# Sample-row accumulator set-up in the output transpose stage: PE transposes, PSUM evacuation, an SBUF-to-SBUF copy, and the matmuls that follow

A Trainium2 kernel in raw Bass, reviewed for correctness before it was run.

## The reference

~~~python
import jax, jax.numpy as jnp
from jax import lax
import numpy as np
D_MODEL = 2048
BATCH = 1
SEQ = 256
DEPTH = 1
DEC_BATCH = 8
DEC_SEQ = 1
PAST_LEN = 2048
PAGE_SIZE = 128
N_MEM = 256
CHUNK = 128
GMLP_GROUPS = 6
GMLP_GROUP_DIM = 128
GMLP_WIDTH = GMLP_GROUPS * GMLP_GROUP_DIM
POOL_WINDOWS = (2, 4, 8, 16)
POOL_GROUPS = len(POOL_WINDOWS)
POOL_GROUP_DIM = 192
POOL_WIDTH = POOL_GROUPS * POOL_GROUP_DIM
POOL_STATE = max(POOL_WINDOWS) - 1
XA_HEADS = 4
XA_HEAD_DIM = 128
XA_WIDTH = XA_HEADS * XA_HEAD_DIM
N_BRANCHES = 3
IN_WIDTH = 2 * GMLP_WIDTH + POOL_WIDTH + XA_WIDTH + N_BRANCHES * D_MODEL
SPLITS = (GMLP_WIDTH, 2 * GMLP_WIDTH, 2 * GMLP_WIDTH + POOL_WIDTH,
          2 * GMLP_WIDTH + POOL_WIDTH + XA_WIDTH)
N_EXPERT_GROUPS = 4
EXPERTS_PER_GROUP = 8
N_EXPERTS = N_EXPERT_GROUPS * EXPERTS_PER_GROUP
TOP_K = 2
D_EXPERT = 512
EPS = 1e-6
kernel_name = "hybrid_gmlp_pool_memxattn_hmoe_step"
def rmsnorm(x, g):
    xf = x.astype(jnp.float32)
    y = xf * lax.rsqrt(jnp.mean(xf * xf, axis=-1, keepdims=True) + EPS)
    return (y * g.astype(jnp.float32)).astype(x.dtype)
def layernorm(x, g, b):
    xf = x.astype(jnp.float32)
    mu = jnp.mean(xf, axis=-1, keepdims=True)
    xc = xf - mu
    var = jnp.mean(xc * xc, axis=-1, keepdims=True)
    return (xc * lax.rsqrt(var + EPS) * g.astype(jnp.float32) + b.astype(jnp.float32)).astype(x.dtype)
def chunk_spatial_gate(u, v, w_s, b_s):
    bsz, L, _ = v.shape
    n_chunks = -(-L // CHUNK)
    pad = n_chunks * CHUNK - L
    vp = jnp.pad(v, ((0, 0), (0, pad), (0, 0))).reshape(bsz, n_chunks, CHUNK, GMLP_GROUPS, GMLP_GROUP_DIM)
    mask = jnp.tril(jnp.ones((CHUNK, CHUNK), dtype=bool))
    w = jnp.where(mask, w_s, 0).astype(v.dtype)
    mixed = jnp.einsum('gij,bcjgh->bcigh', w, vp) + b_s.T.astype(v.dtype)[None, None, :, :, None]
    mixed = mixed.reshape(bsz, n_chunks * CHUNK, GMLP_WIDTH)[:, :L]
    return u * mixed
def multi_scale_pool(p_ext, n_prefix, w_pool, pool_scale):
    T = p_ext.shape[1]
    pf = p_ext.astype(jnp.float32)
    cs = jnp.concatenate([jnp.zeros_like(pf[:, :1]), jnp.cumsum(pf, axis=1)], axis=1)
    t = jnp.arange(T)
    outs = []
    for g, w in enumerate(POOL_WINDOWS):
        lo_c, hi_c = g * POOL_GROUP_DIM, (g + 1) * POOL_GROUP_DIM
        hi = cs[:, 1:, lo_c:hi_c]
        lo = jnp.pad(cs[:, :T + 1 - w, lo_c:hi_c], ((0, 0), (w - 1, 0), (0, 0)))
        cnt = jnp.minimum(t + 1, w).astype(jnp.float32)[None, :, None]
        diff = ((hi - lo) / cnt - pf[:, :, lo_c:hi_c])[:, n_prefix:].astype(p_ext.dtype)
        outs.append(jnp.einsum('blc,cd->bld', diff, w_pool[g]))
    return jnp.concatenate(outs, axis=-1) * pool_scale
def memory_kv(mem, g_mem, w_mkv):
    bsz, m, _ = mem.shape
    kv = rmsnorm(mem, g_mem) @ w_mkv
    k, v = jnp.split(kv, 2, axis=-1)
    return (k.reshape(bsz, m, XA_HEADS, XA_HEAD_DIM), v.reshape(bsz, m, XA_HEADS, XA_HEAD_DIM))
def memory_attention(q, k, v):
    bsz, L = q.shape[0], q.shape[1]
    s = jnp.einsum('blhd,bmhd->bhlm', q * (XA_HEAD_DIM ** -0.5), k.astype(q.dtype)).astype(jnp.float32)
    p = jax.nn.softmax(s, axis=-1).astype(q.dtype)
    o = jnp.einsum('bhlm,bmhd->blhd', p, v.astype(q.dtype))
    return o.reshape(bsz, L, XA_WIDTH)
def mixer_block(x, mem_k, mem_v, pool_prefix, g_mix, w_in, ln_v_g, ln_v_b, w_s, b_s,
                w_pool, pool_scale, w_br_a, w_br_b, w_br_c, w_o):
    bsz, L, _ = x.shape
    xn = rmsnorm(x, g_mix)
    z = xn @ w_in
    u_pre, v_pre, p_in, q, gate_pre = jnp.split(z, SPLITS, axis=-1)
    u = jax.nn.gelu(u_pre, approximate=False)
    v = layernorm(jax.nn.gelu(v_pre, approximate=False), ln_v_g, ln_v_b)
    br_a = chunk_spatial_gate(u, v, w_s, b_s)
    if pool_prefix is None:
        n_prefix, p_ext = 0, p_in
    else:
        n_prefix = pool_prefix.shape[1]
        p_ext = jnp.concatenate([pool_prefix.astype(p_in.dtype), p_in], axis=1)
    br_b = multi_scale_pool(p_ext, n_prefix, w_pool, pool_scale)
    br_c = memory_attention(q.reshape(bsz, L, XA_HEADS, XA_HEAD_DIM), mem_k, mem_v)
    gates = jax.nn.sigmoid(gate_pre.astype(jnp.float32)).astype(x.dtype).reshape(bsz, L, N_BRANCHES, D_MODEL)
    merged = (gates[:, :, 0] * (br_a @ w_br_a) + gates[:, :, 1] * (br_b @ w_br_b)
              + gates[:, :, 2] * (br_c @ w_br_c))
    return x + merged @ w_o, v, p_ext[:, -POOL_STATE:]
def hierarchical_moe(x, g_ffn, w_rg, b_rg, w_re, b_re, w_gate, w_up, w_down):
    bsz, L, _ = x.shape
    xn = rmsnorm(x, g_ffn).reshape(bsz * L, D_MODEL)
    g_logits = (xn @ w_rg).astype(jnp.float32) + b_rg.astype(jnp.float32)
    g_probs = jax.nn.softmax(g_logits, axis=-1)
    grp = jnp.argmax(g_logits, axis=-1)
    p_grp = jnp.take_along_axis(g_probs, grp[:, None], axis=-1)
    e_logits = jnp.einsum('nd,gde->nge', xn, w_re).astype(jnp.float32) + b_re.astype(jnp.float32)
    e_sel = jnp.take_along_axis(e_logits, grp[:, None, None], axis=1)[:, 0]
    top_v, top_i = lax.top_k(e_sel, TOP_K)
    top_w = jax.nn.softmax(top_v, axis=-1) * p_grp
    flat_idx = grp[:, None] * EXPERTS_PER_GROUP + top_i
    combine = jnp.sum(jax.nn.one_hot(flat_idx, N_EXPERTS, dtype=jnp.float32) * top_w[..., None], axis=1)
    combine = combine.reshape(-1, N_EXPERT_GROUPS, EXPERTS_PER_GROUP).astype(x.dtype)
    out = jnp.zeros_like(xn)
    for g in range(N_EXPERT_GROUPS):
        h = jax.nn.silu(jnp.einsum('nd,edf->nef', xn, w_gate[g])) * jnp.einsum('nd,edf->nef', xn, w_up[g])
        out = out + jnp.einsum('nef,efd->nd', h * combine[:, g, :, None], w_down[g])
    return x + out.reshape(bsz, L, D_MODEL)
def setup_inputs(seed: int = 0) -> dict:
    key = jax.random.key(seed)
    ks = iter(jax.random.split(key, 48))
    f32 = jnp.float32
    def nrm(shape, scale):
        return jax.random.normal(next(ks), shape, f32) * scale
    def gain(shape):
        return 1.0 + 0.05 * jax.random.normal(next(ks), shape, f32)
    G, E = N_EXPERT_GROUPS, EXPERTS_PER_GROUP
    return {
        "x_prompt": nrm((BATCH, SEQ, D_MODEL), 1.0),
        "x_sample": nrm((DEC_BATCH, DEC_SEQ, D_MODEL), 1.0),
        "mem_prompt": nrm((BATCH, N_MEM, D_MODEL), 1.0),
        "cache_mem_k": nrm((DEPTH, DEC_BATCH, N_MEM, XA_HEADS, XA_HEAD_DIM), 1.0),
        "cache_mem_v": nrm((DEPTH, DEC_BATCH, N_MEM, XA_HEADS, XA_HEAD_DIM), 1.0),
        "state_pool": nrm((DEPTH, DEC_BATCH, POOL_STATE, POOL_WIDTH), 1.0),
        "g_mix": gain((DEPTH, D_MODEL)),
        "w_in": nrm((DEPTH, D_MODEL, IN_WIDTH), D_MODEL ** -0.5),
        "ln_v_g": gain((DEPTH, GMLP_WIDTH)),
        "ln_v_b": nrm((DEPTH, GMLP_WIDTH), 0.02),
        "w_s": nrm((DEPTH, GMLP_GROUPS, CHUNK, CHUNK), CHUNK ** -0.5),
        "b_s": gain((DEPTH, GMLP_GROUPS, CHUNK)),
        "w_pool": nrm((DEPTH, POOL_GROUPS, POOL_GROUP_DIM, POOL_GROUP_DIM), POOL_GROUP_DIM ** -0.5),
        "pool_scale": gain((DEPTH, POOL_WIDTH)),
        "g_mem": gain((DEPTH, D_MODEL)),
        "w_mkv": nrm((DEPTH, D_MODEL, 2 * XA_WIDTH), D_MODEL ** -0.5),
        "w_br_a": nrm((DEPTH, GMLP_WIDTH, D_MODEL), GMLP_WIDTH ** -0.5),
        "w_br_b": nrm((DEPTH, POOL_WIDTH, D_MODEL), POOL_WIDTH ** -0.5),
        "w_br_c": nrm((DEPTH, XA_WIDTH, D_MODEL), XA_WIDTH ** -0.5),
        "w_o": nrm((DEPTH, D_MODEL, D_MODEL), D_MODEL ** -0.5),
        "g_ffn": gain((DEPTH, D_MODEL)),
        "w_rg": nrm((DEPTH, D_MODEL, G), D_MODEL ** -0.5),
        "b_rg": nrm((DEPTH, G), 0.01),
        "w_re": nrm((DEPTH, G, D_MODEL, E), D_MODEL ** -0.5),
        "b_re": nrm((DEPTH, G, E), 0.01),
        "w_gate": nrm((DEPTH, G, E, D_MODEL, D_EXPERT), D_MODEL ** -0.5),
        "w_up": nrm((DEPTH, G, E, D_MODEL, D_EXPERT), D_MODEL ** -0.5),
        "w_down": nrm((DEPTH, G, E, D_EXPERT, D_MODEL), D_EXPERT ** -0.5),
        "g_final": gain((D_MODEL,)),
    }
def reference(x_prompt, x_sample, mem_prompt, cache_mem_k, cache_mem_v, state_pool,
              g_mix, w_in, ln_v_g, ln_v_b, w_s, b_s, w_pool, pool_scale, g_mem, w_mkv,
              w_br_a, w_br_b, w_br_c, w_o, g_ffn, w_rg, b_rg, w_re, b_re,
              w_gate, w_up, w_down, g_final):
    h_p, h_s = x_prompt, x_sample
    mk_p, mv_p, ps_p, ps_s, gv_s = [], [], [], [], []
    for l in range(DEPTH):
        mix_w = (g_mix[l], w_in[l], ln_v_g[l], ln_v_b[l], w_s[l], b_s[l], w_pool[l], pool_scale[l],
                 w_br_a[l], w_br_b[l], w_br_c[l], w_o[l])
        ffn_w = (g_ffn[l], w_rg[l], b_rg[l], w_re[l], b_re[l], w_gate[l], w_up[l], w_down[l])
        k_p, v_p = memory_kv(mem_prompt, g_mem[l], w_mkv[l])
        h_p, _, pool_p = mixer_block(h_p, k_p, v_p, None, *mix_w)
        h_p = hierarchical_moe(h_p, *ffn_w)
        h_s, v_s, pool_s = mixer_block(h_s, cache_mem_k[l], cache_mem_v[l], state_pool[l], *mix_w)
        h_s = hierarchical_moe(h_s, *ffn_w)
        mk_p.append(k_p)
        mv_p.append(v_p)
        ps_p.append(pool_p)
        ps_s.append(pool_s)
        gv_s.append(v_s)
    y_prompt = rmsnorm(h_p, g_final)
    y_sample = rmsnorm(h_s, g_final)
    return (y_prompt, y_sample, jnp.stack(mk_p), jnp.stack(mv_p), jnp.stack(ps_p),
            jnp.stack(ps_s), jnp.stack(gv_s))
_drawn_inputs = setup_inputs
def setup_inputs(seed=0):
    import zlib
    import numpy as np
    out = dict(_drawn_inputs(seed))
    spreads = {}
    factors = {'ln_v_b': 2.935, 'b_re': 8.39}
    for name, (base, spread) in spreads.items():
        noise = np.random.default_rng([zlib.crc32(name.encode()), seed]).standard_normal(out[name].shape)
        drawn = base * np.exp(spread * noise) if base else spread * noise
        out[name] = __import__('jax').numpy.asarray(drawn.astype(out[name].dtype))
    for name, factor in factors.items():
        out[name] = (out[name] * factor).astype(out[name].dtype)
    return out
~~~

## The kernel before

This version passed the check below.

Parts that the change does not touch are left out, as marked.

~~~python
import concourse.bass as bass
from concourse import mybir
from contextlib import ExitStack
F32 = mybir.dt.float32
F32R = mybir.dt.float32r
I32 = mybir.dt.int32
ALU = mybir.AluOpType
ACT = mybir.ActivationFunctionType
AX = mybir.AxisListType
P = 128
D = 2048
KT = D // P
TP, TS = 256, 8
T = TP + TS
TILES = ((0, P), (P, P), (TP, TS))
NM = 256
NH, DH = 4, 128
GG = 6
BW = GG * P
PG = 192
WINDOWS = (2, 4, 8, 16)
NST = 15
PAD = 16
NG, NE = 4, 8
NX = NG * NE
DE = 512
EPS = 1e-6
SCALE = float(DH) ** -0.5
CAP = 32
EPR = 4
ROUNDS = NX // EPR
CHUNK = 4096
CC = CHUNK // KT
FAR = 10000.0
N_MKV, N_Z, N_GRP = 4, 22, 8
N_OUT = N_Z + 8 * N_GRP
POOL_LO = 10
PIECES = 2
LN_SQRT = 1
LO_AFTER_LOAD = ((), (), (), (14,), (), (15,), (), (16,), (), (17, 18, 19), (), (20,), (21,), (), (), ())
Z_COLS = (768, 1024, 1280, 2304, 2560, 1536, 1792, 2048, 0, 256, 512)
GATE_COL = 2816
Z_V, Z_Q, Z_P, Z_U, Z_G = 8, 14, 18, 24, 30
Z_O = Z_G + 6 * N_GRP
Z_END = Z_O + 16
ESLOTS = 8
EORDER = (4, 5, 7, 6, 1, 0, 3, 2)
EARLY = 5
CPR = 24
CREDIT = ESLOTS
# ... lines 51 to 55 left out
A_MEM = _span(8)
A_X = _span(9)
A_KT = _span(4)
A_WS = _span(2)
A_VN = _span(6)
A_QN = _span(1)
A_QB = _span(TS)
A_SC = [_span(1), _span(1)]
A_ST = _span(2)
A_SS = _span(1)
A_SP = _span(1)
A_HEAD = []
# ... lines 68 to 71 left out
A_PN = _span(2)
A_MX = _span(5)
A_PL = _span(6)
A_O = _span(KT)
A_LT = _span(1)
A_POS = _span(1)
A_E = _n
AUX = 5
JPR = 22
JOB_LATE, JOB_PW, JOB_H, JOB_NEXT, JOB_S = 8, 11, 12, 13, (14, 17, 20)
S0, G0 = 32, 64
ACC = ((0, P, 0, P), (0, P, P, P), (S0, S0 + TS, TP - S0, S0 + TS))
HRING = 4
ROWS_AT = (0, P, 3 * P)
GF_BANK = (0, 1, 5, 0)
def branch_kernel(nc, io, outs):
    (x_prompt, x_sample, x_cols, mem_prompt, cache_k, cache_v, state_pool, g_mix, w_in, ln_v_g, ln_v_b,
     w_s, b_s, w_pool, pool_scale, g_mem, w_mkv, w_br_a, w_br_b, w_br_c, w_o, g_ffn, w_rg, b_rg,
     w_re, b_re, expert_chunks, g_final) = io
    (y_prompt, y_sample, new_k, new_v, new_st_p, new_st_s, new_gv) = outs
    ctx = ExitStack()
    with ctx:
        def sb(name, n, dt=F32):
            return ctx.enter_context(nc.sbuf_tensor(name, [P, n], dt))
        def sem(name):
            return ctx.enter_context(nc.semaphore(name))
# ... lines 98 to 101 left out
        side = sb("side", 17456)
        ident = sb("ident", P)
        small = sb("small", 272)
        npass_i = sb("npass_i", 1, I32)
        bank = [ctx.enter_context(nc.psum_tensor(f"bank{i}", [P, 512], F32)) for i in range(8)]
# ... lines 107 to 254 left out
        hrow = x_all.rearrange("p (t j c) -> p t j c", t=3, j=KT)
        def acc(t, c0, c1):
            return acc2[:, t, c0:c1] if t < 2 else x[S0:S0 + TS, 2, c0:c1]
        gmixc, gmemc = view(small, 0, KT), view(small, 16, KT)
# ... lines 259 to 293 left out
        merge_step = sem("merge_step")
        sq_blk, h_var, h_sqrt, lgt_ready, rows_last = (
            sem("sq_blk"), sem("h_var"), sem("h_sqrt"), sem("lgt_ready"), sem("rows_last"))
        sv_ready, sv_done, lg_ready = sem("sv_ready"), sem("sv_done"), sem("lg_ready")
        raw_full = [sem("raw0_full"), sem("raw1_full")]
        hi_done, lo_done, lo_pool, br_split, x_step = (
            sem("hi_done"), sem("lo_done"), sem("lo_pool"), sem("br_split"), sem("x_step"))
        sp_step, gffnr_in, xcol_in = sem("sp_step"), sem("gffnr_in"), [sem("xcol0_in"), sem("xcol1_in")]
        lg_exp_in, lg_exp = sem("lg_exp_in"), sem("lg_exp")
        hg_ready, acc_ready, p_hot, x_zero = sem("hg_ready"), sem("acc_ready"), sem("p_hot"), sem("x_zero")
        tri_ok, sel_ready, np_ready = sem("tri_ok"), sem("sel_ready"), sem("np_ready")
        e_used, p_ready, p_step, silu_done, h_ready, y_ready = (
            sem("e_used"), sem("p_ready"), sem("p_step"), sem("silu_done"), sem("h_ready"), sem("y_ready"))
        sq_done, f_var, f_sqrt, f_rms = sem("sq_done"), sem("f_var"), sem("f_sqrt"), sem("f_rms")
        half_full, gf_ready, gf_done = sem("half_full"), sem("gf_ready"), sem("gf_done")
        y_final, ya_final, fin_ready, fin_sq, y_zero = (
            sem("y_final"), sem("ya_final"), sem("fin_ready"), sem("fin_sq"), sem("y_zero"))
        def raw_count(n, g=0):
            if n < N_Z:
                return 16 * (n // 2 + 1)
            if n < N_OUT:
                return g * 96 + (16 * (N_Z // 2) + (96 if n - N_Z >= 6 else 16 * ((n - N_Z) // 2 + 1)))
            return 16 * (N_Z // 2) + 96 * N_GRP + 16 * ((n - N_OUT) // 2 + 1)
        def lo_after(n, g=0):
            if n < POOL_LO:
                return lo_done, PIECES * (n + 1)
            if n < N_Z:
# ... lines 321 to 332 left out
        MKV_SLOT = (1, 0, 3, 2)
# ... lines 334 to 336 left out
        def early_load(sp, n):
            c0 = Z_COLS[n // 2] + n % 2 * P
            sp.dma_start(raw[n % 2], win_v[:, :, c0:c0 + P]).then_inc(raw_full[n % 2], 16)
        def gate_load(sp, g, u):
            b = u % 2
            src = win_v[:, :, bass.ds(g * CC + (GATE_COL + u // 2 * D + b * P), P)]
            sp.dma_start(raw[b], src).then_inc(raw_full[b], 16)
        def branch_load(sp, cols, b):
            sp.dma_start(raw[b][:, 0:6, :], bra_v[:, :, cols]).then_inc(raw_full[b], 16)
            sp.dma_start(raw[b][:, 6:12, :], brb_v[:, :, cols]).then_inc(raw_full[b], 16)
            sp.dma_start(raw[b][:, 12:16, :], brc_v[:, :, cols]).then_inc(raw_full[b], 16)
        block = ctx.enter_context(nc.Block())
        @block.sync
        def _(sp):
# ... lines 351 to 353 left out
            sp.dma_start(x[:, 0, :], x_prompt[0, 0:P, :]).then_inc(x_in, 16)
            sp.dma_start(x[:, 1, :], x_prompt[0, P:TP, :]).then_inc(x_in, 16)
            sp.wait_ge(x_zero, 1)
            sp.dma_start(x[0:TS, 2, :], x_sample[:, 0, :]).then_inc(x_in, 16)
# ... lines 358 to 376 left out
            def residual(k):
                sp.dma_start(hcol[:, k % HRING:k % HRING + 2, :], x_cols[:, k:k + 2, :]).then_inc(xcol_in[k // 2 % 2], 16)
            def expert_load(c, round_of):
                s = EORDER[c % ESLOTS]
# ... lines 381 to 429 left out
            for i in range(4):
                t, cols = i // 2, slice(i % 2 * 1024, (i % 2 + 1) * 1024)
                sp.wait_ge(y_final, i + 1)
                if i == 3:
                    sp.wait_ge(ya_final, 1)
                sp.dma_start(y_prompt[0, t * P:(t + 1) * P, cols], acc2[:, t, cols]).then_inc(y_out, 16)
            sp.wait_ge(y_final, 5)
            sp.wait_ge(ya_final, 2)
# ... lines 438 to 440 left out
        def _(pool):
            nc.gpsimd.memset(ident[:, :], 0.0).then_inc(pool_chain, 1)
            pool.wait_ge(pool_chain, 1)
            nc.gpsimd.affine_select(out=ident[:, :], in_=ident[:, :], compare_op=ALU.not_equal, fill=1.0, base=0,
# ... lines 445 to 465 left out
            nc.gpsimd.iota(rc, pattern=[[0, 4], [1, 16]], base=1, channel_multiplier=0,
                           allow_small_or_imprecise_dtypes=True).then_inc(rc_ok, 1)
            pool.wait_ge(const_in, 64)
            nc.gpsimd.affine_select(out=wsN, in_=wsN, compare_op=ALU.is_ge, fill=0.0, base=0,
# ... lines 470 to 528 left out
            nc.gpsimd.iota(cut2, pattern=[[1, NE]], base=2 - (NE - 1), channel_multiplier=0,
                           allow_small_or_imprecise_dtypes=True).then_inc(tri_ok, 1)
            nc.gpsimd.iota(cut1, pattern=[[1, NE]], base=1 - (NE - 1), channel_multiplier=0,
                           allow_small_or_imprecise_dtypes=True).then_inc(tri_ok, 1)
            nc.gpsimd.iota(cidx, pattern=[[1, CAP]], base=0, channel_multiplier=0,
                           allow_small_or_imprecise_dtypes=True).then_inc(tri_ok, 1)
            nc.gpsimd.iota(rev, pattern=[[-1, NE]], base=NE, channel_multiplier=0,
                           allow_small_or_imprecise_dtypes=True).then_inc(tri_ok, 1)
            nc.gpsimd.iota(thr, pattern=[[CAP, 9]], base=0, channel_multiplier=0,
                           allow_small_or_imprecise_dtypes=True).then_inc(tri_ok, 1)
            nc.gpsimd.memset(ones, 1.0).then_inc(pool_chain, 1)
            pool.wait_ge(pool_chain, 3)
            nc.gpsimd.affine_select(out=tri, in_=ones, compare_op=ALU.is_gt, fill=0.0, base=0,
                                    pattern=[[1, P]], channel_multiplier=-1).then_inc(tri_ok, 1)
            nc.gpsimd.memset(PwT, 0.0).then_inc(y_ready, 1)
            nc.gpsimd.affine_select(out=before_me, in_=ones[:, 0:NE * NE].rearrange("p (i j) -> p i j", i=NE),
                                    compare_op=ALU.is_gt, fill=0.0, base=0, pattern=[[1, NE], [-1, NE]],
                                    channel_multiplier=0).then_inc(tri_ok, 1)
        @block.scalar
        def _(act):
            with nc.allow_non_contiguous_dma(reason="per-channel gains, 64 bytes a partition"):
                act.dma_start(gmemc, g_mem[0].rearrange("(p j) -> p j", j=KT)).then_inc(gcol_in, 16)
                act.dma_start(gmixc, g_mix[0].rearrange("(p j) -> p j", j=KT)).then_inc(gcol_in, 16)
            chain = [0]
            def link(ins):
                chain[0] += 1
                ins.then_inc(act_chain, 1)
                act.wait_ge(act_chain, chain[0])
            act.wait_ge(ss_zero, 3)
            for t in range(2):
                act.wait_ge(mem_in[t], 16)
                link(nc.scalar.activation(trunk[:, 0:D], mem[:, t, :], ACT.Square, accum_out=ssm[:, t:t + 1]))
                act.wait_ge(mem_var, t + 1)
                nc.scalar.activation(rm[:, t:t + 1], ssm[:, t:t + 1], ACT.Sqrt).then_inc(mem_sqrt, 1)
            act.wait_ge(x_in, 48)
            for t, (_, n) in enumerate(TILES):
                link(nc.scalar.activation(trunk[0:n, 0:D], x[0:n, t, :], ACT.Square, accum_out=ssx[0:n, t:t + 1]))
            act.wait_ge(x_var, 1)
            nc.scalar.activation(rx, ssx, ACT.Sqrt).then_inc(x_sqrt, 1)
# ... lines 568 to 570 left out
            def split_hi(b, count, used):
                act.wait_ge(raw_full[b], count)
                act.wait_ge(*used)
                for p in range(PIECES):
                    js = slice(p * KT // PIECES, (p + 1) * KT // PIECES)
                    nc.scalar.activation(w_hi[b][:, js, :], raw[b][:, js, :], ACT.Copy).then_inc(hi_done, 1)
            def next_hi(n):
                k = n - Z_V + 2
                split_hi(k % 2, raw_count(k), (z_ready, n + 1))
            for n in range(Z_V):
# ... lines 581 to 583 left out
                dst = (kvK if c < 2 else kvV)[:, t, (c % 2) * CC:(c % 2 + 1) * CC]
                nc.scalar.activation(dst, ps[:, 0:CC], ACT.Copy).then_inc(z_done, 1)
            split_hi(1, raw_count(1), (z_ready, Z_V))
            for n in range(Z_V, Z_Q):
                next_hi(n)
                nc.scalar.activation(vT[:, n - Z_V, :], take_z(n)[:, 0:T], ACT.Gelu).then_inc(z_done, 1)
            for n in range(Z_Q, Z_P):
                next_hi(n)
                nc.scalar.activation(qT[:, n - Z_Q, :], take_z(n)[:, 0:T], ACT.Copy).then_inc(z_done, 1)
            for n in range(Z_P, Z_U):
                if n == Z_P + LN_SQRT:
                    act.wait_ge(ln_var, 1)
                    nc.scalar.activation(lvar, lvar, ACT.Sqrt).then_inc(ln_sqrt, 1)
                next_hi(n)
                nc.scalar.activation(pT[:, n - Z_P, PAD:PAD + T], take_z(n)[:, 0:T], ACT.Copy).then_inc(z_done, 1)
            def row_squares(k):
                act.wait_ge(aux_ready, A_O + k + 1)
                ps = bank[2 + (A_O + k) % AUX]
                for t, (_, n) in enumerate(TILES):
                    c0 = ROWS_AT[t]
                    nc.scalar.activation(sq_rows[0:n, t, :], ps[0:n, c0:c0 + P], ACT.Square, scale=D ** -0.5,
                                         accum_out=ssk[0:n, t, k:k + 1]).then_inc(sq_blk, 1)
            def exp_head(hd):
                act.wait_ge(negm_ready, hd + 1 + (hd > 1))
                if hd == 0:
                    act.wait_ge(kv_out, 64)
                ps = bank[2 + A_SC[hd] % AUX]
                for t in range(2):
                    ins = nc.scalar.activation(Pp[hd % 2][t],
                                               ps[:, t * NM:(t + 1) * NM], ACT.Exp, bias=negm[:, t:t + 1],
                                               scale=SCALE, accum_out=rs[:, t:t + 1])
                    if t == 0:
                        link(ins)
# ... lines 617 to 623 left out
            nc.scalar.activation(Ps[0:32, :], bank[2 + A_SS % AUX][0:32, 0:256], ACT.Exp, bias=snegm[0:32],
                                 scale=SCALE, accum_out=srs[0:32]).then_inc(exp_done, 1)
            take_u(Z_U)
            take_u(Z_U + 1)
# ... lines 628 to 641 left out
            act.wait_ge(gffnr_in, 16)
            for k in range(KT):
                if k + 2 < KT:
                    split_hi(k % 2, raw_count(N_OUT + k + 2), (z_ready, Z_O + k + 1))
                act.wait_ge(z_done, Z_O + k + 1)
                if k >= 2:
                    act.wait_ge(lg_ready, k - 1)
                nc.scalar.activation(hgT[:, k % 2, :], hcol[:, k % HRING, :], ACT.Copy, scale=gffnr[:, k:k + 1]).then_inc(hg_ready, 1)
                row_squares(k)
            act.wait_ge(h_var, 1)
            nc.scalar.activation(rh, ssh, ACT.Sqrt, bias=eps_col).then_inc(h_sqrt, 1)
            ps = bank[2 + (A_O + KT - 1) % AUX]
            nc.scalar.activation(x[0:TS, 2, D - P:D], ps[0:TS, 3 * P:4 * P], ACT.Copy)
            nc.scalar.activation(x[S0:S0 + TS, 2, D - P:D], ps[S0:S0 + TS, 2 * P:3 * P], ACT.Copy)
            nc.scalar.activation(x[:, 0:2, D - P:D], ps[:, 0:2 * P].rearrange("p (t c) -> p t c", t=2),
                                 ACT.Copy).then_inc(rows_last, 1)
            act.wait_ge(lg_exp_in, 1)
            nc.scalar.activation(r4[0], r4[0], ACT.Exp).then_inc(lg_exp, 1)
            act.wait_ge(z_ready, Z_END)
            for n in range(4):
                act.wait_ge(gf_ready, n + 1)
                nc.scalar.activation(gfin[:, n * 512:(n + 1) * 512], bank[GF_BANK[n]][:, :], ACT.Copy).then_inc(gf_done, 1)
            act.wait_ge(lg_exp_in, 2)
            nc.scalar.activation(r1[5], r1[5], ACT.Exp).then_inc(lg_exp, 1)
            for t in range(2):
                nc.scalar.activation(acc2[:, t, :], x[:, t, :], ACT.Copy).then_inc(acc_ready, 1)
            act.wait_ge(np_ready, 1)
            npass = act.value_load(npass_i[0:1, 0:1], min_val=1, max_val=9)
            with act.Fori(0, npass) as k:
                with act.Fori(0, ROUNDS) as r:
# ... lines 672 to 674 left out
                    for n in range(4):
                        act.wait_ge(e_used, it * CPR + (CREDIT + 18 + 2 * n))
                        if n == 3:
                            act.wait_ge(sq_done, it * 9 + 10)
                        nc.scalar.activation(y[:, n, :], bank[2 + n][:, :], ACT.Copy).then_inc(y_ready, 1)
                        if n == 0:
                            nc.scalar.activation(ssf[:, 2:3], eps_col, ACT.Sqrt)
                        for t, (p0, p1, _, _) in enumerate(ACC):
                            if n == 3:
                                break
                            q = 3 * n + t
                            act.wait_ge(aux_done, it * JPR + (A_E + JOB_S[n] + t + 1))
                            act.wait_ge(sq_done, it * 9 + (q + 1))
                            nc.scalar.activation(y[p0:p1, 3, :], acc(t, n * 512, (n + 1) * 512), ACT.Square,
                                                 scale=D ** -0.5, accum_out=ssh4[p0:p1, t, n:n + 1]).then_inc(sq_done, 1)
            act.wait_ge(f_var, 1)
            for t, (p0, p1, _, _) in enumerate(ACC):
                act.wait_ge(fin_ready, t + 1)
                nc.scalar.activation(y[p0:p1, t, :], bank[2 + t][p0:p1, :], ACT.Square, scale=D ** -0.5,
                                     accum_out=ssf[p0:p1, t:t + 1]).then_inc(fin_sq, 1)
                act.wait_ge(fin_sq, t + 1)
                nc.scalar.activation(rx[p0:p1, t:t + 1], ssf[p0:p1, t:t + 1], ACT.Sqrt,
                                     bias=ss_most[p0:p1, t:t + 1]).then_inc(f_sqrt, 1)
            act.wait_ge(f_rms, 2)
            nc.scalar.activation(acc2[:, 1, 1024:1536], acc2[:, 1, 1024:1536], ACT.Copy, scale=rx[:, 1:2]).then_inc(ya_final, 1)
            act.wait_ge(f_rms, 3)
            nc.scalar.activation(acc(2, 0, 1536), acc(2, 0, 1536), ACT.Copy, scale=rx[S0:S0 + TS, 2:3]).then_inc(ya_final, 1)
        @block.vector
        def _(dve):
# ... lines 704 to 711 left out
            V = nc.vector
# ... lines 713 to 728 left out
            def split_x(job, ins_of, hi, lo):
# ... lines 730 to 736 left out
                V.tensor_tensor(lo, p, hi, ALU.subtract).then_inc(aux_done, 1)
            def take_x4(job, q, t0):
                ps = take(job)
                if job > A_X + 1:
# ... lines 741 to 745 left out
            for t in range(2):
# ... lines 747 to 750 left out
                V.tensor_scalar(xs[:, t, :], mem[:, t, :], rm[:, t:t + 1], None, ALU.mult).then_inc(xs_ready, 1)
            def take_t4(job, dst, gain, q, t0):
                ps = take(job)
                V.tensor_tensor(dst[:, 4 * q:4 * q + 4, t0:t0 + P], ps[:, :].rearrange("p (j t) -> p j t", j=4),
# ... lines 755 to 828 left out
            def head_out(hd):
                ps = take(A_HEAD[hd])
                V.tensor_copy(PpT_flat[hd % 2], ps[:, :]).then_inc(aux_done, 1)
                ps = take(A_HEAD[hd] + 1)
                V.tensor_copy(brT[:, 12 + hd, 0:TP], ps[:, 0:TP]).then_inc(aux_done, 1)
            for b in range(TS):
                dve.wait_ge(cache_in[b % 2], 16 * (b // 2 + 1))
# ... lines 836 to 912 left out
            link(V.tensor_tensor(m8, ps[:, 0:GG * TS].rearrange("p (g t) -> p g t", g=GG),
                                 bs[:, :, 0:1].to_broadcast([P, GG, TS]), ALU.add))
            V.tensor_tensor(brT[:, 0:GG, TP:T], brT[:, 0:GG, TP:T], m8, ALU.mult).then_inc(aux_done, 1)
            for k in range(GG):
                ps = take(A_PL + k)
                V.tensor_scalar(brT[:, GG + k, :], ps[:, 0:T], pscale[:, k:k + 1], None, ALU.mult).then_inc(aux_done, 1)
            dve.wait_ge(sv_ready, 1)
            V.tensor_copy(brT[:, 12:16, TP:T], bank[7][:, 0:32].rearrange("p (h b) -> p h b", h=NH)).then_inc(sv_done, 1)
            split_lo(N_Z + 1)
            with dve.Fori(0, N_GRP) as g:
# ... lines 923 to 937 left out
                    V.tensor_tensor(gp[:, 0, :], gp[:, 3, :], gp[:, 2, :], ALU.add).then_inc(merge_step, 1)
                    dve.wait_ge(merge_step, g * 12 + (6 * b + 5))
                    if b == 0:
                        dve.wait_ge(br_split, 2)
                    V.tensor_copy(mg_hi_f[:, bass.ds(g * (2 * T) + b * T, T)], gp[:, 0, :]).then_inc(merge_step, 1)
                    dve.wait_ge(merge_step, g * 12 + (6 * b + 6))
                    V.tensor_tensor(mg_lo_f[:, bass.ds(g * (2 * T) + b * T, T)], gp[:, 0, :],
                                    mg_hi_f[:, bass.ds(g * (2 * T) + b * T, T)], ALU.subtract).then_inc(merged, 1)
            def take_rows(k):
                ps = take(A_O + k)
                dve.wait_ge(sq_blk, 3 * (k + 1))
                cols = slice(k * P, (k + 1) * P)
                V.tensor_copy(x[0:TS, 2, cols], ps[0:TS, 3 * P:4 * P])
                V.tensor_copy(x[S0:S0 + TS, 2, cols], ps[S0:S0 + TS, 2 * P:3 * P])
                V.tensor_copy(x[:, 0:2, cols], ps[:, 0:2 * P].rearrange("p (t c) -> p t c", t=2)).then_inc(aux_done, 1)
            for k in range(KT):
                dve.wait_ge(xcol_in[k // 2 % 2], 16 * (k // 4 + 1))
                dve.wait_ge(z_ready, Z_O + k + 1)
                V.tensor_tensor(hcol[:, k % HRING, :], hcol[:, k % HRING, :], bank[k % 2][:, 0:T], ALU.add).then_inc(z_done, 1)
                if k + 2 < KT:
                    split_lo(N_OUT + k + 2)
                if k < KT - 1:
                    take_rows(k)
            dve.wait_ge(lg_ready, KT)
            V.tensor_copy(lgT[0:36, :], bank[7][0:36, 0:T]).then_inc(lgt_ready, 1)
            dve.wait_ge(sq_blk, 3 * KT)
# ... lines 964 to 969 left out
            link(V.tensor_tensor(lg, ps[:, 0:3 * 36].rearrange("p (t c) -> p t c", t=3),
                                 rh.unsqueeze(2).to_broadcast([P, 3, 36]), ALU.mult))
            dve.wait_ge(rows_last, 1)
            dve.nop().then_inc(aux_done, 1)
            V.tensor_tensor(lg, lg, lgb.unsqueeze(1).to_broadcast([P, 3, 36]), ALU.add).then_inc(aux_done, 1)
# ... lines 975 to 997 left out
            link(V.tensor_tensor(t8, rank, cut2.unsqueeze(1).to_broadcast([P, 3, NE]), ALU.is_lt))
            for p1, t0, t1 in ((P, 0, 2), (TS, 2, 3)):
                n = t1 - t0
                hot = ohg[0:p1, t0:t1].unsqueeze(3).to_broadcast([p1, n, NG, NE])
# ... lines 1002 to 1041 left out
            link(V.tensor_tensor(esel, esel, e2, ALU.add))
            for p1, t0, t1 in ((P, 0, 2), (TS, 2, 3)):
                n = t1 - t0
                hot = ohg[0:p1, t0:t1].unsqueeze(3).to_broadcast([p1, n, NG, NE])
                V.tensor_tensor(comb[0:p1, t0:t1], hot, esel[0:p1, t0:t1].unsqueeze(2).to_broadcast([p1, n, NG, NE]),
                                ALU.mult).then_inc(sel_ready, 1)
            dve.wait_ge(sel_ready, 4)
# ... lines 1049 to 1053 left out
            npass = dve.value_load(npass_i[0:1, 0:1], min_val=1, max_val=9)
            with dve.Fori(0, npass) as k:
                with dve.Fori(0, ROUNDS) as r:
                    it = k * ROUNDS + r
                    def add(n, job):
                        for t, (p0, p1, _, _) in enumerate(ACC):
                            dve.wait_ge(aux_ready, it * JPR + (A_E + job + t + 1))
                            xv = acc(t, n * 512, (n + 1) * 512)
                            V.tensor_tensor(xv, xv, bank[7 - (job + t) % 2][p0:p1, :], ALU.add).then_inc(aux_done, 1)
                    for q in range(1, 8):
                        take_gather(q, it * JPR, q)
                    dve.wait_ge(acc_ready, 2)
                    for t, (p0, p1, _, _) in enumerate(ACC):
                        dve.wait_ge(aux_ready, it * JPR + (A_E + JOB_LATE + t + 1))
                        V.tensor_copy(acc(t, 3 * 512, D), bank[2 + t][p0:p1, :]).then_inc(aux_done, 1)
                    dve.wait_ge(aux_ready, it * JPR + (A_E + JOB_PW + 1))
                    V.tensor_copy(PwT, bank[7 - JOB_PW % 2][:, 0:T]).then_inc(aux_done, 1)
                    slot_hot(bass.ds(r * EPR + EPR, EPR), it + 2)
                    slot_weights(bass.ds(r * EPR + EPR, EPR))
                    dve.wait_ge(silu_done, it + 1)
                    dve.wait_ge(e_used, it * CPR + (CREDIT + 16))
                    V.tensor_tensor(h.rearrange("s j p -> s (j p)"), hs, bank[1][:, :], ALU.mult).then_inc(h_ready, 1)
                    dve.wait_ge(aux_ready, it * JPR + (A_E + JOB_H + 1))
                    V.tensor_copy(hT.rearrange("p j s -> p (j s)"), bank[7 - JOB_H % 2][:, :]).then_inc(aux_done, 1)
                    take_gather(0, it * JPR, JOB_NEXT)
# ... lines 1079 to 1086 left out
            V.tensor_scalar(ss_most, ss_most, EPS, None, ALU.add).then_inc(f_var, 1)
            dve.wait_ge(gf_done, 4)
            for t, (p0, p1, _, _) in enumerate(ACC):
                link(V.tensor_tensor(acc(t, 0, 1536), acc(t, 0, 1536), gfin[p0:p1, 0:1536], ALU.mult))
            def root(t):
                p0, p1, _, _ = ACC[t]
                dve.wait_ge(f_sqrt, t + 1)
                V.reciprocal(rx[p0:p1, t:t + 1], rx[p0:p1, t:t + 1]).then_inc(f_rms, 1)
                dve.wait_ge(f_rms, t + 1)
            def scale(t, c0, c1):
                return V.tensor_scalar(acc(t, c0, c1), acc(t, c0, c1), rx[:, t:t + 1], None, ALU.mult)
            def scale_last(t):
                p0, p1, _, _ = ACC[t]
                return V.scalar_tensor_tensor(out=acc(t, 1536, D), in0=bank[2 + t][p0:p1, :], scalar=rx[p0:p1, t:t + 1],
                                              in1=gfin[p0:p1, 1536:D], op0=ALU.mult, op1=ALU.mult)
            root(0)
            scale(0, 0, 1024).then_inc(y_final, 1)
            scale(0, 1024, 1536)
            scale_last(0).then_inc(y_final, 1)
            root(1)
            scale(1, 0, 1024).then_inc(y_final, 1)
            scale_last(1).then_inc(y_final, 1)
            root(2)
            scale_last(2).then_inc(y_final, 1)
        @block.tensor
        def _(pe):
            mm, tr = nc.tensor.matmul, nc.tensor.transpose
            def aux(job):
                if job >= AUX:
# ... lines 1116 to 1201 left out
            def sample_q(b):
                ps = aux(A_QB + b)
                mm(ps[:, :], ident[0:TS, b:b + 1].to_broadcast([TS, P]), qn[0:TS, :], start=True, stop=True).then_inc(aux_ready, 1)
            def scores(hd):
                ps = aux(A_SC[hd])
# ... lines 1207 to 1281 left out
            for t in range(2):
                for i in range(2):
                    ps, n = aux(A_MX + 2 * t + i), 4 - 2 * i
                    for g in range(n):
                        ins = mm(ps[:, g * P:(g + 1) * P], vN[:, t, (4 * i + g) * P:(4 * i + g + 1) * P], wsT[:, 4 * i + g, :],
                                 start=True, stop=True)
                    ins.then_inc(aux_ready, 1)
            sample_out(6)
            ps = aux(A_MX + 4)
            pe.wait_ge(dg_ready, 1)
            for g in range(GG):
                ins = mm(ps[:, g * TS:(g + 1) * TS], vN[0:TS, 2, g * P:(g + 1) * P], dg[0:TS, g, :], start=True, stop=True)
            ins.then_inc(aux_ready, 1)
            pe.wait_ge(diff_ready, 1)
            pe.wait_ge(pool_in, 128)
            for k in range(GG):
# ... lines 1298 to 1301 left out
                parts = (((0, P, lo, 0),), ((0, 64, lo, P), (64, P, hi, 0)), ((0, P, hi, 64),))[k % 3]
                for o0, o1, ins_of, c0 in parts:
                    for i, (kb, p0, p1) in enumerate(ins_of):
                        ins = mm(ps[o0:o1, 0:T], wp[p0:p1, kb, c0:c0 + o1 - o0], diff[p0:p1, kb, :], start=i == 0, stop=i == 1)
                ins.then_inc(aux_ready, 1)
            sample_out(7)
            pe.wait_ge(aux_done, A_PL + 6)
            pe.wait_ge(sv_done, 1)
            with pe.Fori(0, N_GRP) as g:
                for u in range(6):
                    pe.wait_ge(z_done, g * 6 + (Z_G + u - 1))
                    three_products(bank[u % 2], u % 2, xn_hi, xn_lo, 0, KT, lo_after(N_Z + u, g)).then_inc(z_ready, 1)
                pe.wait_ge(br_split, 2)
                for b in range(2):
                    pe.wait_ge(merged, g * 2 + (b + 1))
                    for i, (k0, k1) in enumerate(((0, 6), (6, 12), (12, 16))):
                        ins = three_products(bank[2 + 3 * b + i], b, br_hi, br_lo, k0, k1,
                                             lo_after(N_Z + 6 + b, g))
                    ins.then_inc(br_ready, 1)
            pe.wait_ge(merged, 2 * N_GRP)
            def out_rows(k):
                ps = aux(A_O + k)
                pe.wait_ge(z_done, Z_O + k + 1)
                for at, t0, cnt in ((0, 0, P), (P, P, P), (2 * P, TP - S0, S0 + TS), (3 * P, TP, TS)):
                    ins = tr(ps[0:cnt, at:at + P], hcol[:, k % HRING, t0:t0 + cnt], ident[:, :])
                ins.then_inc(aux_ready, 1)
            def logits(k):
                pe.wait_ge(hg_ready, k + 1)
                mm(bank[7][0:36, 0:T], wr[:, k, :], hgT[:, k % 2, :], start=k == 0, stop=k == KT - 1).then_inc(lg_ready, 1)
            def beside(k):
                def rows(j):
                    if k == 0 and j >= KT - 2:
                        pe.wait_ge(merged, 2 * N_GRP + j + 3 - KT)
                    if k and j == 8:
                        out_rows(k - 1)
                    if k and j == 12:
                        logits(k - 1)
# ... lines 1339 to 1348 left out
            pe.wait_ge(lgt_ready, 1)
            for t, (t0, cnt) in enumerate(TILES):
                ins = tr(ps[0:cnt, t * 36:(t + 1) * 36], lgT[0:36, t0:t0 + cnt], ident[0:36, 0:36])
            ins.then_inc(aux_ready, 1)
            pe.wait_ge(rows_last, 1)
            pe.wait_ge(aux_done, A_O + KT)
            pe.wait_ge(gfin_in, 16)
            def gain_rows(n):
                mm(bank[GF_BANK[n]][:, :], ident[:, G0:G0 + 1].to_broadcast([P, P]), x[:, 2, n * 512:(n + 1) * 512],
                   start=True, stop=True).then_inc(gf_ready, 1)
            gain_rows(0)
            gain_rows(1)
            for t, (_, _, _, cnt) in enumerate(ACC):
                mm(bank[2 + t][0:cnt, :], ident[:, 0:cnt], x[:, t, 3 * 512:D], start=True, stop=False)
            pe.wait_ge(aux_done, A_LT + 1)
            gain_rows(2)
            pe.wait_ge(sel_ready, 2)
            pe.wait_ge(tri_ok, 9)
            ps = aux(A_POS)
            mm(ps[:, 0:4 * NX], tri, sel4, start=True, stop=False)
            for u in range(3):
                ins = mm(ps[:, (u + 1) * NX:4 * NX].rearrange("p (t x) -> p t x", x=NX), ones,
                         self_[:, u, :].unsqueeze(1).to_broadcast([P, 3 - u, NX]), start=False, stop=u == 2)
            ins.then_inc(aux_ready, 1)
            pe.wait_ge(gf_done, 1)
            gain_rows(3)
            def gather(q, base, job):
                pe.wait_ge(aux_done, base + (A_E + job - 1))
                ps = bank[7 - job % 2]
                for jj in range(2):
                    for t in range(3):
                        ins = mm(ps[:, jj * P:(jj + 1) * P], hrow[:, t, 2 * q + jj, :], Prf[:, t, :],
                                 start=t == 0, stop=t == 2)
                ins.then_inc(aux_ready, 1)
            pe.wait_ge(p_step, 1)
            gather(0, 0, 0)
            pe.wait_ge(np_ready, 1)
            npass = pe.value_load(npass_i[0:1, 0:1], min_val=1, max_val=9)
            pe.wait_ge(aux_done, A_E + 1)
            pe.wait_ge(gf_done, 4)
            with pe.Fori(0, npass) as k:
                with pe.Fori(0, ROUNDS) as r:
# ... lines 1391 to 1394 left out
                    def scatter_late():
                        pe.wait_ge(y_ready, it * 4 + 1)
                        pe.wait_ge(y_zero, 1)
                        for t, (_, _, t0, cnt) in enumerate(ACC):
                            mm(bank[2 + t][0:cnt, :], PwT[:, t0:t0 + cnt], y[:, 3, :], start=False,
                               stop=True).then_inc(aux_ready, 1)
                    def last_columns(t):
                        cnt = ACC[t][3]
                        rows = acc2[:, t, 3 * 512:D] if t < 2 else x[:, 2, 3 * 512:D]
                        mm(bank[2 + t][0:cnt, :], ident[:, 0:cnt], rows, start=True, stop=False)
                    def scatter(n):
                        for t, (_, _, t0, cnt) in enumerate(ACC):
                            ps = eaux(JOB_S[n] + t)
                            if t == 0:
                                pe.wait_ge(y_ready, it * 4 + (n + 2))
                            mm(ps[0:cnt, :], PwT[:, t0:t0 + cnt], y[:, n, :], start=True, stop=True).then_inc(aux_ready, 1)
                    for c in range(CPR):
                        s = EORDER[c % ESLOTS]
# ... lines 1413 to 1448 left out
                        for jj in range(2):
                            if jj and c == CPR - 1:
                                last_columns(2)
                                pe.wait_ge(half_full, it * 16 + 16)
                            for e in range(EPR):
                                sl = slice(e * CAP, (e + 1) * CAP)
# ... lines 1455 to 1463 left out
            for t, (_, _, t0, cnt) in enumerate(ACC):
                mm(bank[2 + t][0:cnt, :], PwT[:, t0:t0 + cnt], y[:, 3, :], start=False, stop=True).then_inc(fin_ready, 1)
_INS = ["x_prompt", "x_sample", "x_cols", "mem_prompt", "cache_mem_k", "cache_mem_v", "state_pool", "g_mix", "w_in", "ln_v_g",
        "ln_v_b", "w_s", "b_s", "w_pool", "pool_scale", "g_mem", "w_mkv", "w_br_a", "w_br_b", "w_br_c", "w_o", "g_ffn",
        "w_rg", "b_rg", "w_re", "b_re", "expert_chunks", "g_final"]
_OUTS = [(1, 256, 2048), (8, 1, 2048), (1, 1, 256, 4, 128), (1, 1, 256, 4, 128), (1, 1, 15, 768), (1, 8, 15, 768),
# ... lines 1470 to 1484 left out
def kernel(**inputs):
# ... lines 1486 to 1492 left out
    for name in _INS:
        a = _np.ascontiguousarray(inputs[name])
        arrays[f"in_{name}"] = a
        ins.append(nc.dram_tensor(f"in_{name}", a.shape, mybir.dt.from_np(a.dtype), kind="ExternalInput").ap())
    for i, shape in enumerate(_OUTS):
        outs.append(nc.dram_tensor(f"out_{i}", shape, F32, kind="ExternalOutput").ap())
# ... lines 1499 to 1502 left out
~~~

## The change

The sample rows of the hidden state are needed twice in `x[:, 2, :]`: at partitions 0–7 for the MoE gather and at 32–39 as the accumulator. The earlier version transposed them twice per block and evacuated both copies from PSUM. This version transposes them once, into columns 2P:3P, and one DMA on the GpSimd queue makes the second copy after the last block. A new semaphore, `acc2_in`, holds back the PE and DVE work that needs the copied rows, which removes a transpose and a small copy from each of the sixteen blocks.

~~~diff
--- before.py
+++ after.py
@@ -81,9 +81,8 @@
 JOB_LATE, JOB_PW, JOB_H, JOB_NEXT, JOB_S = 8, 11, 12, 13, (14, 17, 20)
 S0, G0 = 32, 64
 ACC = ((0, P, 0, P), (0, P, P, P), (S0, S0 + TS, TP - S0, S0 + TS))
 HRING = 4
-ROWS_AT = (0, P, 3 * P)
 GF_BANK = (0, 1, 5, 0)
 def branch_kernel(nc, io, outs):
     (x_prompt, x_sample, x_cols, mem_prompt, cache_k, cache_v, state_pool, g_mix, w_in, ln_v_g, ln_v_b,
      w_s, b_s, w_pool, pool_scale, g_mem, w_mkv, w_br_a, w_br_b, w_br_c, w_o, g_ffn, w_rg, b_rg,
@@ -304,9 +303,9 @@
         tri_ok, sel_ready, np_ready = sem("tri_ok"), sem("sel_ready"), sem("np_ready")
         e_used, p_ready, p_step, silu_done, h_ready, y_ready = (
             sem("e_used"), sem("p_ready"), sem("p_step"), sem("silu_done"), sem("h_ready"), sem("y_ready"))
         sq_done, f_var, f_sqrt, f_rms = sem("sq_done"), sem("f_var"), sem("f_sqrt"), sem("f_rms")
-        half_full, gf_ready, gf_done = sem("half_full"), sem("gf_ready"), sem("gf_done")
+        half_full, gf_ready, gf_done, acc2_in = sem("half_full"), sem("gf_ready"), sem("gf_done"), sem("acc2_in")
         y_final, ya_final, fin_ready, fin_sq, y_zero = (
             sem("y_final"), sem("ya_final"), sem("fin_ready"), sem("fin_sq"), sem("y_zero"))
         def raw_count(n, g=0):
             if n < N_Z:
@@ -543,8 +542,10 @@
             nc.gpsimd.memset(PwT, 0.0).then_inc(y_ready, 1)
             nc.gpsimd.affine_select(out=before_me, in_=ones[:, 0:NE * NE].rearrange("p (i j) -> p i j", i=NE),
                                     compare_op=ALU.is_gt, fill=0.0, base=0, pattern=[[1, NE], [-1, NE]],
                                     channel_multiplier=0).then_inc(tri_ok, 1)
+            pool.wait_ge(rows_last, 1)
+            pool.dma_start(x[S0:S0 + TS, 2, :], x[0:TS, 2, :]).then_inc(acc2_in, 16)
         @block.scalar
         def _(act):
             with nc.allow_non_contiguous_dma(reason="per-channel gains, 64 bytes a partition"):
                 act.dma_start(gmemc, g_mem[0].rearrange("(p j) -> p j", j=KT)).then_inc(gcol_in, 16)
@@ -599,10 +600,9 @@
             def row_squares(k):
                 act.wait_ge(aux_ready, A_O + k + 1)
                 ps = bank[2 + (A_O + k) % AUX]
                 for t, (_, n) in enumerate(TILES):
-                    c0 = ROWS_AT[t]
-                    nc.scalar.activation(sq_rows[0:n, t, :], ps[0:n, c0:c0 + P], ACT.Square, scale=D ** -0.5,
+                    nc.scalar.activation(sq_rows[0:n, t, :], ps[0:n, t * P:(t + 1) * P], ACT.Square, scale=D ** -0.5,
                                          accum_out=ssk[0:n, t, k:k + 1]).then_inc(sq_blk, 1)
             def exp_head(hd):
                 act.wait_ge(negm_ready, hd + 1 + (hd > 1))
                 if hd == 0:
@@ -650,10 +650,9 @@
                 row_squares(k)
             act.wait_ge(h_var, 1)
             nc.scalar.activation(rh, ssh, ACT.Sqrt, bias=eps_col).then_inc(h_sqrt, 1)
             ps = bank[2 + (A_O + KT - 1) % AUX]
-            nc.scalar.activation(x[0:TS, 2, D - P:D], ps[0:TS, 3 * P:4 * P], ACT.Copy)
-            nc.scalar.activation(x[S0:S0 + TS, 2, D - P:D], ps[S0:S0 + TS, 2 * P:3 * P], ACT.Copy)
+            nc.scalar.activation(x[0:TS, 2, D - P:D], ps[0:TS, 2 * P:3 * P], ACT.Copy)
             nc.scalar.activation(x[:, 0:2, D - P:D], ps[:, 0:2 * P].rearrange("p (t c) -> p t c", t=2),
                                  ACT.Copy).then_inc(rows_last, 1)
             act.wait_ge(lg_exp_in, 1)
             nc.scalar.activation(r4[0], r4[0], ACT.Exp).then_inc(lg_exp, 1)
@@ -946,10 +945,9 @@
             def take_rows(k):
                 ps = take(A_O + k)
                 dve.wait_ge(sq_blk, 3 * (k + 1))
                 cols = slice(k * P, (k + 1) * P)
-                V.tensor_copy(x[0:TS, 2, cols], ps[0:TS, 3 * P:4 * P])
-                V.tensor_copy(x[S0:S0 + TS, 2, cols], ps[S0:S0 + TS, 2 * P:3 * P])
+                V.tensor_copy(x[0:TS, 2, cols], ps[0:TS, 2 * P:3 * P])
                 V.tensor_copy(x[:, 0:2, cols], ps[:, 0:2 * P].rearrange("p (t c) -> p t c", t=2)).then_inc(aux_done, 1)
             for k in range(KT):
                 dve.wait_ge(xcol_in[k // 2 % 2], 16 * (k // 4 + 1))
                 dve.wait_ge(z_ready, Z_O + k + 1)
@@ -1062,8 +1060,9 @@
                             V.tensor_tensor(xv, xv, bank[7 - (job + t) % 2][p0:p1, :], ALU.add).then_inc(aux_done, 1)
                     for q in range(1, 8):
                         take_gather(q, it * JPR, q)
                     dve.wait_ge(acc_ready, 2)
+                    dve.wait_ge(acc2_in, 16)
                     for t, (p0, p1, _, _) in enumerate(ACC):
                         dve.wait_ge(aux_ready, it * JPR + (A_E + JOB_LATE + t + 1))
                         V.tensor_copy(acc(t, 3 * 512, D), bank[2 + t][p0:p1, :]).then_inc(aux_done, 1)
                     dve.wait_ge(aux_ready, it * JPR + (A_E + JOB_PW + 1))
@@ -1321,10 +1320,10 @@
             pe.wait_ge(merged, 2 * N_GRP)
             def out_rows(k):
                 ps = aux(A_O + k)
                 pe.wait_ge(z_done, Z_O + k + 1)
-                for at, t0, cnt in ((0, 0, P), (P, P, P), (2 * P, TP - S0, S0 + TS), (3 * P, TP, TS)):
-                    ins = tr(ps[0:cnt, at:at + P], hcol[:, k % HRING, t0:t0 + cnt], ident[:, :])
+                for t, (t0, cnt) in enumerate(TILES):
+                    ins = tr(ps[0:cnt, t * P:(t + 1) * P], hcol[:, k % HRING, t0:t0 + cnt], ident[:, :])
                 ins.then_inc(aux_ready, 1)
             def logits(k):
                 pe.wait_ge(hg_ready, k + 1)
                 mm(bank[7][0:36, 0:T], wr[:, k, :], hgT[:, k % 2, :], start=k == 0, stop=k == KT - 1).then_inc(lg_ready, 1)
@@ -1357,10 +1356,10 @@
                 mm(bank[GF_BANK[n]][:, :], ident[:, G0:G0 + 1].to_broadcast([P, P]), x[:, 2, n * 512:(n + 1) * 512],
                    start=True, stop=True).then_inc(gf_ready, 1)
             gain_rows(0)
             gain_rows(1)
-            for t, (_, _, _, cnt) in enumerate(ACC):
-                mm(bank[2 + t][0:cnt, :], ident[:, 0:cnt], x[:, t, 3 * 512:D], start=True, stop=False)
+            for t in range(2):
+                mm(bank[2 + t][:, :], ident[:, :], x[:, t, 3 * 512:D], start=True, stop=False)
             pe.wait_ge(aux_done, A_LT + 1)
             gain_rows(2)
             pe.wait_ge(sel_ready, 2)
             pe.wait_ge(tri_ok, 9)
@@ -1371,8 +1370,10 @@
                          self_[:, u, :].unsqueeze(1).to_broadcast([P, 3 - u, NX]), start=False, stop=u == 2)
             ins.then_inc(aux_ready, 1)
             pe.wait_ge(gf_done, 1)
             gain_rows(3)
+            pe.wait_ge(acc2_in, 16)
+            mm(bank[4][0:S0 + TS, :], ident[:, 0:S0 + TS], x[:, 2, 3 * 512:D], start=True, stop=False)
             def gather(q, base, job):
                 pe.wait_ge(aux_done, base + (A_E + job - 1))
                 ps = bank[7 - job % 2]
                 for jj in range(2):
~~~

## The check

The check is the build for the chip, then a run in the instruction-level simulator with its race detector on. The run must end, and the outputs must be finite and agree with the reference within bounds. The ways it can end:

A. it passes
B. a data race: two accesses to the same memory (SBUF, PSUM or DRAM) that nothing orders, a PSUM bank conflict among them
C. a semaphore race: a wait that different increments can meet, or an increment or clear that is not ordered with a wait and can change what the wait sees
D. deadlock or hang: instructions wait on each other for ever, whether the build finds the cycle, the simulator stops, or the run times out
E. NaN or inf turns up in an output or on the way
F. wrong values: finite, but they differ from the reference by more than the check allows
G. a read of memory that was never written or still holds another tile's data, or an access out of bounds
H. the build refuses the kernel: no space, an operand or instruction that the hardware rules do not allow, or a check of the builder such as low-precision accumulation
I. the chip stops the program with an error

## The review, before the run

**Layout of the single transpose.** `out_rows` now writes `ps[0:cnt, t * P:(t + 1) * P]` for the three TILES. `row_squares` reads the same columns, and `take_rows` and the ACT copy of the last block read `ps[0:TS, 2 * P:3 * P]`. Writer and readers agree on 8 rows at columns 256–383. There is still one `aux_ready` per block, and `sq_blk` still rises by 3 per block. Safe.

**Source of the DMA.** The DMA reads `x[0:TS, 2, :]`. Columns 0–1919 come from DVE in `take_rows(0..14)`. ACT writes columns 1920–2047 before the instruction that carries `rows_last`. ACT waits on `h_var` first, and DVE raises that after its last `take_rows`. Thus `rows_last` covers both writers. Nothing later writes rows 0–7. Safe.

**Counts and progress.** `acc2_in` receives one 16 and is awaited at 16 by PE once and by DVE on every trip. It is never cleared, so later trips pass. The DMA is last in the GpSimd program, after every `tri_ok` increment, and `rows_last` does not depend on any later PE work. There is no cycle.

**Bank 4.** The last output block's bank is read by ACT before `rows_last`. The moved seed `mm(bank[4][0:S0 + TS, :], ...)` comes later in PE order. The intervening gain rows use banks 0, 1, 5 and 0. The position job could not use bank 4 in the old order either, because that seed was already open. The first loop write into bank 4 follows the seed. Safe.

**Readers of the copied rows, partitions 32–39 of `x[:, 2, :]`.**
- The bank 4 seed follows `pe.wait_ge(acc2_in, 16)`. Ordered.
- `gather(0, 0, 0)` reads `hrow[:, t, ...]` on all partitions, after that same wait. Ordered.
- DVE's `tensor_copy(acc(t, 3 * 512, D), ...)` and the later adds follow `dve.wait_ge(acc2_in, 16)`. Ordered.
- The ACT squares of `acc(2, ...)` follow DVE through `aux_done`. Ordered.
- `gain_rows(0)` to `gain_rows(3)` are not ordered with the copy. Their moving operand is `x[:, 2, n * 512:(n + 1) * 512]`, with no partition limit, so they read all 128 partitions, including 32–39.

**The doubtful place, worked out.** Before the gain rows, PE waits for `rows_last` ≥ 1, `aux_done` ≥ A_O + KT and `gfin_in` ≥ 16. GpSimd issues its DMA on `rows_last` ≥ 1 alone. The same event therefore releases both sides.

The DMA writes 8 partitions × 2048 columns. The four gain rows read columns 0–511, 512–1023, 1024–1535 and 1536–2047 of those same partitions. The PE wait on `acc2_in` stands after `gain_rows(3)`, and GpSimd waits on nothing that PE raises after a gain row, such as `gf_ready`. No chain runs either way.

The Trainium skill's "DMA: Bandwidth & Descriptors" gives a fixed cost of about 2 µs per DMA and makes the completion semaphore the ordering tool. Gain rows 0 and 1 can issue at once, so the accesses should overlap in time as well.

In the old version DVE and ACT wrote rows 32–39 before `rows_last` and `aux_done`, so these reads were ordered. The change moved the write past the point that protected them.

**Numerics.** The stationary operand `ident[:, G0:G0 + 1]` is nonzero only in row 64, so the products of rows 32–39 are zero with either the old or the new finite content. Row 64 is not written by the DMA. The gain values should be right, but zero weights do not remove the read.

**Remaining doubts.** `ROWS_AT` is deleted, and a use in an omitted part would stop the build, but its visible use is replaced. The DMA operands are plain 8-row fp32 slices of one tensor and stay in bounds.

The place that deserves least trust is the unordered pair of `pool.dma_start(x[S0:S0 + TS, 2, :], ...)` and `gain_rows`.

Chances: A 7%, B 86%, C 1%, D 1%, E 1%, F 1%, G 1%, H 2%, I 0%.

Forecast: B

## The result

The version failed with a data race.

~~~text
RaceCondition: Single-core race (core 0)
READ(x_all) without proper synchronization with prior op WRITE(x_all) that updates acc2_in to 16, but this READ only waited on acc2_in >= 0. The prior op is SDMA packets on SWDGE queue 0 (qPoolDynamic) engines 0,1,2,3,4,5,6,7 (#48 on engine 0).
Prior Instruction I-787 :  PL DMACopy wait:S[rows_last]>=1 out=[dt.float32@x_all_set+200704:[[6144, 8], [1, 2048]]] in=[dt.float32@x_all_set+4096:[[6144, 8], [1, 2048]]] queue=qPoolDynamic mode=Copy oob_is_err=True cce_op=AluOpType.bypass single_packet=False ant_dge_precooked=False  update:S[acc2_in]+=16
Current Instruction I-5554 :  PE Matmult wait:S[gfin_in]>=16 out=[dt.float32@bank0_set:[[512, 128], [1, 512]]] in=[dt.float32@x_all_set+4096:[[6144, 128], [1, 512]], dt.float32@ident_set+64:[[128, 128], [0, 128]]] start_tensor_calc=True stop_tensor_calc=True tile_size=(128, 128) tile_position=(0, 0)  update:S[gf_ready]++1
~~~

## The repair

A later version passed the same check. Against the failing version:

~~~diff
--- before.py
+++ after.py
@@ -1347,19 +1347,19 @@
             ps = aux(A_LT)
             pe.wait_ge(lgt_ready, 1)
             for t, (t0, cnt) in enumerate(TILES):
                 ins = tr(ps[0:cnt, t * 36:(t + 1) * 36], lgT[0:36, t0:t0 + cnt], ident[0:36, 0:36])
             ins.then_inc(aux_ready, 1)
             pe.wait_ge(rows_last, 1)
             pe.wait_ge(aux_done, A_O + KT)
             pe.wait_ge(gfin_in, 16)
             def gain_rows(n):
-                mm(bank[GF_BANK[n]][:, :], ident[:, G0:G0 + 1].to_broadcast([P, P]), x[:, 2, n * 512:(n + 1) * 512],
+                mm(bank[GF_BANK[n]][:, :], ident[G0:P, G0:G0 + 1].to_broadcast([P - G0, P]), x[G0:P, 2, n * 512:(n + 1) * 512],
                    start=True, stop=True).then_inc(gf_ready, 1)
             gain_rows(0)
             gain_rows(1)
             for t in range(2):
                 mm(bank[2 + t][:, :], ident[:, :], x[:, t, 3 * 512:D], start=True, stop=False)
             pe.wait_ge(aux_done, A_LT + 1)
             gain_rows(2)
             pe.wait_ge(sel_ready, 2)
             pe.wait_ge(tri_ok, 9)
~~~

## Why

**The two instructions.** The write is `pool.dma_start(x[S0:S0 + TS, 2, :], x[0:TS, 2, :])`. The tool prints its destination as `x_all_set+200704:[[6144, 8], [1, 2048]]`. Since 200704 = 32 × 6144 + 4096, it covers partitions 32 to 39, from element 4096 on, which is all 2048 columns of tile index 2.

The read is a `PE Matmult` on `x_all_set+4096:[[6144, 128], [1, 512]]`. That is all 128 partitions, columns 0 to 511 of the same tile index. Its other operand starts at `ident_set+64` with step 0, which is `ident[:, G0:G0 + 1].to_broadcast([P, P])`. It writes bank 0 and starts at column 0, so it is `gain_rows(0)`. `gain_rows(3)` also uses bank 0 but starts at column 1536. The two accesses share 8 partitions × 512 columns.

**Why nothing orders them.** GpSimd issues the copy after `pool.wait_ge(rows_last, 1)`. PE passes the same `rows_last` value, then `aux_done` and `gfin_in`, and issues the gain row. None of these waits depends on the copy. PE's `pe.wait_ge(acc2_in, 16)` stands after `gain_rows(3)`, so the message says the read `only waited on acc2_in >= 0`. The other direction is open too, because GpSimd waits on nothing that a gain row raises.

Before the change, DVE and ACT wrote rows 32 to 39, and the waits on `aux_done` and `rows_last` covered those writes. The change moved the write behind `rows_last`. It gave new waits to the consumers that need the copied rows, but not to the gain rows, which only pass over them.

**The repair.** One replaced line does all of it: the `mm` inside `gain_rows` now takes `ident[G0:P, G0:G0 + 1]` and `x[G0:P, 2, ...]`. The read covers partitions 64 to 127. The copy reads 0 to 7 and writes 32 to 39, so the ranges are disjoint whatever the timing. This is a cure, because the conflicting access no longer exists.

The result is unchanged. Column 64 of the identity is nonzero only at row 64, and row 64 is still in the slice. The line serves all four gain rows. Every other line in the hunk is context, and the `acc2_in` waits stay as they were.

The repaired version passed, so the rest of the change also passes this check: the single transpose, the moved bank 4 seed and the DVE wait.

**Not settled.** The tool stopped at `gain_rows(0)`. Gain rows 1 to 3 read other columns of the same partitions without an `acc2_in` wait, but no message names them. Moving `pe.wait_ge(acc2_in, 16)` ahead of `gain_rows(0)` should also order the pair, at the price of PE waiting for the copy; not run.

## On a chip

The race is real on a chip, since nothing in the code orders the copy against the gain rows, but wrong numbers are unlikely: rows 32 to 39 meet zero entries of the identity column, so any finite content adds nothing. Harm would need a NaN or inf in those rows before or during the copy, and the lines that set their earlier content are left out. This rests on the code alone; no chip run is shown.

## The review in hindsight

The review was right, and named the pair that the tool reported. The deciding step was listing readers of the copied rows by the partitions in their access patterns instead of by the values they need: "Their moving operand is `x[:, 2, n * 512:(n + 1) * 512]`, with no partition limit, so they read all 128 partitions, including 32–39." It then tested both directions, `acc2_in` for PE and `gf_ready` for GpSimd, before calling the pair unordered. It also kept apart the two questions of value and order: "zero weights do not remove the read."

One small flaw: the numerics paragraph speaks of "either the old or the new finite content". That the old content of rows 32 to 39 was finite depends on initialisation outside the printed lines, so it should have been marked as assumed. The claim that DVE raises `h_var` after its last `take_rows` also rests on lines left out, though the repaired version, which leaves that part as it was, passed with the race detector on. Neither affects the forecast.

## What to carry to other kernels

When a write moves to another engine or to a DMA, list every instruction whose access pattern overlaps any part of the destination, including matmuls that multiply those rows by zero, and find the wait that orders each one. A selector matmul with a full-partition operand reads every partition; slicing both operands to the partitions that carry the selected row can remove the dependency without adding a wait. Being released by the same semaphore value does not order two engines with each other: by the Trainium skill's "DMA: Bandwidth & Descriptors", a DMA's data is known to have landed only once its completion semaphore has its full increment.
